# A change to a kernel

A Trainium2 kernel in Tile. Each change is traced through the code before it is run; then its result is given, and at the end why.

## The reference

~~~python
import jax, jax.numpy as jnp
from jax import lax
import numpy as np
D_MODEL = 4096
BATCH = 1
SEQ = 256
DEPTH = 1
N_BRANCHES = 2
POOL_WIDTH = D_MODEL // 2
CONV_WIDTH = D_MODEL // 2
POOL_WINDOWS = (2, 4, 8, 16)
N_POOL_GROUPS = len(POOL_WINDOWS)
POOL_GROUP_DIM = POOL_WIDTH // N_POOL_GROUPS
CONV_K = 3
NORM_EPS = 1e-6
SPLIT_SIZES = (POOL_WIDTH, POOL_WIDTH, CONV_WIDTH, CONV_WIDTH, CONV_WIDTH, CONV_WIDTH,
               N_BRANCHES * D_MODEL)
PROJ_WIDTH = sum(SPLIT_SIZES)
SPLIT_POINTS = tuple(int(v) for v in np.cumsum(SPLIT_SIZES)[:-1])
kernel_name = "hybrid_pool_shortconv_gated_merge"
def rmsnorm(x, w):
    xf = x.astype(jnp.float32)
    y = xf * lax.rsqrt(jnp.mean(xf * xf, axis=-1, keepdims=True) + NORM_EPS)
    return (y * w.astype(jnp.float32)).astype(x.dtype)
def causal_multiscale_pool(u, pool_w, pool_scale):
    b, s, _ = u.shape
    ug = u.reshape(b, s, N_POOL_GROUPS, POOL_GROUP_DIM).astype(jnp.float32)
    cs = lax.cumsum(ug, axis=1)
    cs_pad = jnp.concatenate([jnp.zeros((b, 1, N_POOL_GROUPS, POOL_GROUP_DIM), jnp.float32), cs], axis=1)
    t1 = jnp.arange(1, s + 1, dtype=jnp.float32)
    pooled = []
    for g, w in enumerate(POOL_WINDOWS):
        upper = cs_pad[:, 1:, g]
        lower = jnp.concatenate([jnp.zeros((b, w - 1, POOL_GROUP_DIM), jnp.float32),
                                 cs_pad[:, : s + 1 - w, g]], axis=1)
        count = jnp.minimum(t1, jnp.float32(w))[None, :, None]
        pooled.append((upper - lower) / count - ug[:, :, g])
    pooled = jnp.stack(pooled, axis=2).astype(u.dtype)
    mixed = jnp.einsum('bsgc,gcd->bsgd', pooled, pool_w)
    return mixed.reshape(b, s, POOL_WIDTH) * pool_scale
def causal_gated_shortconv(u, b_gate, c_gate, conv_w, conv_b):
    s = u.shape[1]
    v = c_gate * u
    vpad = jnp.pad(v, ((0, 0), (CONV_K - 1, 0), (0, 0)))
    y = conv_b + sum(conv_w[k] * vpad[:, k:k + s] for k in range(CONV_K))
    return b_gate * y
def setup_inputs(seed: int = 0) -> dict:
    key = jax.random.key(seed)
    ks = jax.random.split(key, 11)
    d = D_MODEL
    x = jax.random.normal(ks[0], (BATCH, SEQ, d), jnp.float32)
    norm_w = 1.0 + 0.02 * jax.random.normal(ks[1], (DEPTH, d), jnp.float32)
    w_in = jax.random.normal(ks[2], (DEPTH, d, PROJ_WIDTH), jnp.float32) * d ** -0.5
    pool_w = jax.random.normal(ks[3], (DEPTH, N_POOL_GROUPS, POOL_GROUP_DIM, POOL_GROUP_DIM), jnp.float32) * POOL_GROUP_DIM ** -0.5
    pool_scale = 1.0 + 0.1 * jax.random.normal(ks[4], (DEPTH, POOL_WIDTH), jnp.float32)
    conv_w = jax.random.normal(ks[5], (DEPTH, CONV_K, CONV_WIDTH), jnp.float32) * CONV_K ** -0.5
    conv_b = 0.02 * jax.random.normal(ks[6], (DEPTH, CONV_WIDTH), jnp.float32)
    gate_b = 0.02 * jax.random.normal(ks[7], (DEPTH, N_BRANCHES, d), jnp.float32)
    w_branch = jax.random.normal(ks[8], (DEPTH, N_BRANCHES, POOL_WIDTH, d), jnp.float32) * POOL_WIDTH ** -0.5
    w_out = jax.random.normal(ks[9], (DEPTH, d, d), jnp.float32) * d ** -0.5
    final_norm_w = 1.0 + 0.02 * jax.random.normal(ks[10], (d,), jnp.float32)
    return {"x": x, "norm_w": norm_w, "w_in": w_in, "pool_w": pool_w,
            "pool_scale": pool_scale, "conv_w": conv_w, "conv_b": conv_b,
            "gate_b": gate_b, "w_branch": w_branch, "w_out": w_out,
            "final_norm_w": final_norm_w}
def reference(x, norm_w, w_in, pool_w, pool_scale, conv_w, conv_b, gate_b, w_branch, w_out, final_norm_w):
    b, s, d = x.shape
    for l in range(DEPTH):
        h = rmsnorm(x, norm_w[l])
        proj = jnp.einsum('bsd,de->bse', h, w_in[l])
        u_p, z_p, u_c, b_c, c_c, z_c, g_logit = jnp.split(proj, SPLIT_POINTS, axis=-1)
        y_pool = causal_multiscale_pool(u_p, pool_w[l], pool_scale[l]) * jax.nn.silu(z_p)
        y_conv = causal_gated_shortconv(u_c, b_c, c_c, conv_w[l], conv_b[l]) * jax.nn.silu(z_c)
        ys = jnp.stack([y_pool, y_conv], axis=2)
        br = jnp.einsum('bsnc,ncd->bsnd', ys, w_branch[l])
        gates = jax.nn.sigmoid(g_logit.reshape(b, s, N_BRANCHES, d) + gate_b[l])
        merged = jnp.sum(gates * br, axis=2)
        x = x + jnp.einsum('bsd,de->bse', merged, w_out[l])
    return rmsnorm(x, final_norm_w)
_drawn_inputs = setup_inputs
def setup_inputs(seed=0):
    import zlib
    import numpy as np
    out = dict(_drawn_inputs(seed))
    spreads = {}
    factors = {'norm_w': 3.857, 'conv_b': 40.237, 'gate_b': 8.0, 'final_norm_w': 8.125, 'pool_scale': 8.0}
    for name, (base, spread) in spreads.items():
        noise = np.random.default_rng([zlib.crc32(name.encode()), seed]).standard_normal(out[name].shape)
        drawn = base * np.exp(spread * noise) if base else spread * noise
        out[name] = __import__('jax').numpy.asarray(drawn.astype(out[name].dtype))
    for name, factor in factors.items():
        out[name] = (out[name] * factor).astype(out[name].dtype)
    return out
~~~

## The kernel

This version passes the check below. Parts that the changes do not touch are left out, as marked.

~~~python
from collections import deque
from contextlib import ExitStack
import concourse.bass as bass
import concourse.tile as tile
from concourse import mybir
from concourse.masks import make_identity
from concourse._compat import with_exitstack
F32 = mybir.dt.float32
F32R = mybir.dt.float32r
BF16 = mybir.dt.bfloat16
AF = mybir.ActivationFunctionType
ALU = mybir.AluOpType
P = 128
T = 256
D = 4096
HALF = D // 2
NU = 1024
NH = 512
EPS = 1e-6
WINDOWS = (2, 4, 8, 16)
KB = 256
NP_X, NS_X = 10, 6
NP_Y, NS_Y = 6, 2
RING = 60
NRAW = 3
AHEAD = 3
TICK = 6
WARM = 10
TAIL = 3
@with_exitstack
def hybrid_block(ctx: ExitStack, tc: tile.TileContext, x, norm_w, w_in, pool_w, pool_scale,
# ... lines 32 to 36 left out
    def act(dst, src, func=AF.Copy, **kw):
        return pin(nc.scalar.activation(dst, src, func, **kw))
    def tt(dst, a, b, op):
        return pin(nc.vector.tensor_tensor(out=dst, in0=a, in1=b, op=op))
    def mul(dst, a, b):
        return tt(dst, a, b, ALU.mult)
    def add(dst, a, b):
        return tt(dst, a, b, ALU.add)
    def sub(dst, a, b):
        return tt(dst, a, b, ALU.subtract)
    def stt(dst, a, s, b, op0, op1, **kw):
        return pin(nc.vector.scalar_tensor_tensor(out=dst, in0=a, scalar=s, in1=b, op0=op0, op1=op1, **kw))
    def load(dst, src):
        return pin(nc.sync.dma_start(dst, src))
    def move(dst, src):
        return pin(nc.gpsimd.dma_start(dst, src))
    const = ctx.enter_context(tc.tile_pool(name="const", bufs=1))
    PSUM = bass.MemoryType.PSUM
    psum = ctx.enter_context(tc.tile_pool(name="psum", bufs=1, space=PSUM))
    dram = ctx.enter_context(tc.tile_pool(name="dram", bufs=1, space=bass.MemoryType.DRAM))
    def sb(name, shape, dt=F32):
        return const.tile(shape, dt, name=name)
# ... lines 59 to 61 left out
    R = sb("R", [P, 2, NU])
    E = sb("E", [P, 2, NU])
    Y = sb("Y", [P, 2, NU])
    V = sb("V", [P, 2, NH])
# ... lines 66 to 73 left out
    PE0 = psum.tile([P, 2, NH], F32, name="sums0")
    PE1 = [psum.tile([P, NH], F32, name=f"sums1{n}") for n in range(2)]
    PF = [psum.tile([P, NH], F32, name=f"shared{i}") for i in range(4)]
    gates_d = dram.tile([2, 4, P, 2, NU], F32, name="gates_d")
    y_d = dram.tile([2, 2, P, 4, 2, T], F32, name="y_d")
    m_d = dram.tile([4, P, 4, 2, T], F32, name="m_d")
    z_d = dram.tile([2, P, 2, NU], F32, name="z_d")
    o_d = dram.tile([3, P, 2, NU], F32, name="o_d")
    xrows = xf.rearrange("(t p) d -> p t d", p=P)
    xhome = (R, E, Y, R)
    def xs(a, b, t=None):
        q = xhome[a // NU]
        s = slice(a % NU, (b - 1) % NU + 1)
        return q[:, :, s] if t is None else q[:, t, s]
    def load_x(a, b, queue=None):
        pin((queue or nc.sync).dma_start(xs(a, b), xrows[:, :, a:b]))
    opening = ExitStack()
    ctx.enter_context(opening)
    op = opening.enter_context(tc.tile_pool(name="opening", bufs=1))
# ... lines 93 to 95 left out
    def p_slot(i):
        return arena[:, 4 * KB * i:4 * KB * (i + 1)].rearrange("p (a k t c) -> p a k t c", a=2, k=2, t=2)
    def s_slot(i):
        o = 4 * KB * NP_X + 7 * KB * i
        return arena[:, o:o + 7 * KB].rearrange("p (a o c) -> p a o c", a=2, o=7)
    def sp_slot(i):
        o = 4 * KB * NP_X + 7 * KB * i
        return arena[:, o:o + 4 * KB].rearrange("p (a k t c) -> p a k t c", a=2, k=2, t=2)
    Q3, Q5, Q6, Q7, A12, A22, A11, A21 = range(8)
    class Operand:
        def __init__(self, kind, view, region):
            self.kind, self.view, self.region = kind, view, region
            self.ready = False
    busy = {}
    class Ring:
        def __init__(self, size):
            self.size, self.head, self.live = size, 0, []
        def alloc(self, n):
            at = self.head if self.head + n <= self.size else 0
            for a, m, _ in self.live:
                if at < a + m and a < at + n:
                    return None
            if at == 0 and self.head + n > self.size and any(a >= self.head for a, _, _ in self.live):
                return None
            block = [at, n, False]
            self.live.append(block)
            self.head = at + n
            return block
        def release(self, block):
            block[2] = True
            while self.live and self.live[0][2]:
                self.live.pop(0)
    rg = Ring(RING)
    def piece(block, off, n):
        o = (block[0] + off) * KB
        return ring[:, o:o + n * KB]
    class Step:
        def __init__(self, unit, kind, src=None, op=None, **kw):
            self.unit, self.kind, self.src, self.op = unit, kind, src, op
            self.__dict__.update(kw)
            self.raw = None
            self.pre = []
        def micros(self):
            r = None if self.src is None else self.raw
            def both(block):
                self.h = piece(block, 0, 8).rearrange("p (k n) -> p k n", k=2)
                self.l = piece(block, 8, 8).rearrange("p (k n) -> p k n", k=2)
                self.block = block
                q = r.rearrange("p (k n) -> p k n", k=2)
                if self is steps[0]:
                    for k in range(2):
                        act(self.h[:, k], q[:, k])
                        sub(self.l[:, k], q[:, k], self.h[:, k].bitcast(F32))
                else:
                    act(self.h, q)
                    sub(self.l, q, self.h.bitcast(F32))
            if self.kind in "PN":
                return self.pre + [(16, None, both)]
            if self.kind == "S":
                q = r.rearrange("p (i n) -> p i n", i=4)
                tv = V
                def sums(_):
                    add(tv, q[:, 0:1].to_broadcast([P, 2, NH]), q[:, 1:3])
                def direct(block):
                    self.bd = block
                    self.dh = piece(block, 0, 6).rearrange("p (i n) -> p i n", i=3)
                    self.dl = piece(block, 6, 6).rearrange("p (i n) -> p i n", i=3)
                    act(self.dh, q[:, 1:4])
                    add(q[:, 0], tv[:, 0], q[:, 2])
                    sub(self.dl, q[:, 1:4], self.dh.bitcast(F32))
                    add(q[:, 1], q[:, 0], q[:, 3])
                def t13(block):
                    self.b13 = block
                    self.h13 = piece(block, 0, 4).rearrange("p (i n) -> p i n", i=2)
                    self.l13 = piece(block, 4, 4).rearrange("p (i n) -> p i n", i=2)
                    act(self.h13, tv)
                    sub(self.l13, tv, self.h13.bitcast(F32))
                def t24(block):
                    self.b24 = block
                    self.h24 = piece(block, 0, 4).rearrange("p (i n) -> p i n", i=2)
                    self.l24 = piece(block, 4, 4).rearrange("p (i n) -> p i n", i=2)
                    act(self.h24, q[:, 0:2])
                    sub(self.l24, q[:, 0:2], self.h24.bitcast(F32))
                return self.pre + [(0, None, sums), (12, None, direct), (8, None, t13), (8, None, t24)]
            if self.kind == "B":
                def parts(block):
                    self.block = block
                    self.h = piece(block, 0, 8).rearrange("p (t n) -> p t n", t=2)
                    self.l = piece(block, 8, 8).rearrange("p (t n) -> p t n", t=2)
                    act(self.h, R)
                    sub(self.l, R, self.h.bitcast(F32))
                return [(16, lambda: self.unit.flags.get("base"), parts)]
            if self.kind == "M":
                g = self.g
                e = E.rearrange("p a n -> p (a n)")[:, g * 1024:(g + 1) * 1024].rearrange(
                    "p (k t) -> p k t", k=4)
                def weights(block):
                    self.bw = block
                    self.h = piece(block, 0, 8).rearrange("p (k n) -> p k n", k=4)
                    self.l = piece(block, 8, 8).rearrange("p (k n) -> p k n", k=4)
                    q = r.rearrange("p (k n) -> p k n", k=4)
                    act(self.h, q)
                    sub(self.l, q, self.h.bitcast(F32))
                def pooled(block):
                    self.ba = block
                    self.ah = piece(block, 0, 4).rearrange("p (k t) -> p k t", k=4)
                    self.al = piece(block, 4, 4).rearrange("p (k t) -> p k t", k=4)
                    act(self.ah, e)
                    sub(self.al, e, self.ah.bitcast(F32))
                return [(16, None, weights), (8, lambda: self.unit.flags.get(f"pooled{g}"), pooled)]
        def groups(self):
            gs = []
            if self is steps[0]:
                for k in range(2):
                    for i in range(3):
                        for t in range(2):
                            for n in range(2):
                                cs = slice(n * NH, (n + 1) * NH)
                                ah, al = self.op.standing(k, t)
                                h, l = self.h[:, k, cs], self.l[:, k, cs]
                                gs.append([("E", t, n), [((ah, h), (al, h), (ah, l))[i]], None])
                gs[-1][2] = [self.block]
            elif self.kind in "PN":
                for t in self.toks:
                    for n in self.halves:
                        cs = slice(n * NH, (n + 1) * NH)
                        mm = {"E": [], "F": []}
                        for k in range(2):
                            ah, al = self.op.standing(k, t)
                            h, l = self.h[:, k, cs], self.l[:, k, cs]
                            mm["F" if self.kind == "N" and k == 0 else "E"] += [(ah, h), (ah, l), (al, h)]
                        gs += [[(b, t, n), mm[b], None] for b in "FE" if mm[b]]
                if self.final:
                    gs[-1][2] = [self.block]
            elif self.kind == "S":
                prods = {"M1": (A11, self.dh, self.dl, 0, ("F", 0, 0)),
                         "N3": (Q3, self.dh, self.dl, 1, ("E", 0, 0)),
                         "M2": (A12, self.dh, self.dl, 2, ("E", 0, 1)),
                         "N5": (Q5, self.h13, self.l13, 0, ("F", 0, 1)),
                         "N7": (Q7, self.h13, self.l13, 1, ("F", 1, 0)),
                         "N6": (Q6, self.h24, self.l24, 0, ("F", 1, 1)),
                         "N4": (A22, self.h24, self.l24, 1, ("E", 1, 1))}
                order = ("N3", "M2", "N4", "M1", "N5", "N7", "N6") if self.closing else (
                    "M1", "N3", "M2", "N5", "N7", "N6", "N4")
                v = self.op.view
                left = {id(self.bd): [self.bd, 3], id(self.b13): [self.b13, 2], id(self.b24): [self.b24, 2]}
                which = {"M1": self.bd, "N3": self.bd, "M2": self.bd, "N5": self.b13, "N7": self.b13,
                         "N6": self.b24, "N4": self.b24}
                for nm in order:
                    o, h, l, i, bank = prods[nm]
                    mm = [(v[:, 0, o], h[:, i]), (v[:, 0, o], l[:, i]), (v[:, 1, o], h[:, i])]
                    e = left[id(which[nm])]
                    e[1] -= 1
                    gs.append([bank, mm, [e[0]] if e[1] == 0 else None])
            return gs
    class Unit:
        def __init__(self, name, src, seq, ops, epi, scaled=False, before=None, dst=None):
            self.name, self.scaled, self.before, self.epi, self.dst = name, scaled, before, epi, dst or R
            self.flags = {}
            self.steps = []
            for kind, i in seq:
                if kind in "PSN":
                    self.steps.append(Step(self, kind, src(i).rearrange("(k p) n -> p k n", p=P), ops[i],
                                           toks=(0, 1), halves=(0, 1), final=True, closing=False))
                elif kind == "B":
                    self.steps.append(Step(self, "B", band=i))
                elif kind == "M":
                    self.steps.append(Step(self, "M", pw[i].rearrange("(k p) n -> p k n", p=P), g=i % 2))
            self.s = any(st.kind == "S" for st in self.steps)
            self.n = any(st.kind == "N" for st in self.steps)
            main = [st for st in self.steps if st.kind in "PSN"]
            if main[-1].kind == "S":
                main[-1].closing = True
            self.total, self.seen = {}, {}
            for st in main:
                if st.kind in "PN":
                    for t in range(2):
                        for n in range(2):
                            for k in "FE":
                                b = (k, t, n)
                                more = (6 if k == "E" else 0) if st.kind == "P" else 3
                                self.total[b] = self.total.get(b, 0) + more
                else:
                    for b in (("F", 0, 0), ("E", 0, 0), ("E", 0, 1), ("F", 0, 1), ("F", 1, 0), ("F", 1, 1),
                              ("E", 1, 1)):
                        self.total[b] = self.total.get(b, 0) + 3
        def closed(self, *banks):
            return all(self.seen.get(b, 0) == self.total.get(b, 0) for b in banks)
    SHARED = [("F", t, n) for t in range(2) for n in range(2)]
    def bank_of(b):
        kind, t, n = b
        return PF[2 * t + n] if kind == "F" else PE1[n] if t else PE0[:, n]
    def shared(i):
        return PF[i]
    def evacuate(u, t):
        dst = E if u.s or u.n else u.dst
        kw = dict(scale=rin[:, t:t + 1]) if u.scaled else {}
        if t == 0:
            act(dst[:, t], PE0.rearrange("p n c -> p (n c)"), **kw)
        else:
            for n in range(2):
                act(dst[:, t, n * NH:(n + 1) * NH], PE1[n], **kw)
    def join(u):
        u.flags["joined"] = True
        def q(t, n):
            return u.dst[:, t, n * NH:(n + 1) * NH]
        act(q(0, 1), shared(0))
        add(q(1, 0), q(0, 1), shared(3))
        add(q(1, 1), q(1, 0), shared(2))
        sub(q(0, 0), shared(1), q(1, 0))
        sub(q(1, 0), q(0, 0), shared(2))
    def combine(u):
        d = u.dst
        if u.s:
            if not u.flags.get("joined"):
                join(u)
            add(d, d, E)
        elif u.n:
            for i in range(4):
                cs = slice((i % 2) * NH, (i % 2 + 1) * NH)
                add(d[:, i // 2, cs], shared(i), E[:, i // 2, cs])
        u.flags["base"] = True
    def transposes(src, done):
        items = []
        for j in range(4):
            def f(j=j):
                for i in range(2):
                    for t in range(2):
                        c = (2 * j + i) * P
                        pin(nc.tensor.transpose(shared(j)[:, i * T + t * P:i * T + (t + 1) * P],
                                                src[:, t, c:c + P], ident))
                done(j)
            items.append(f)
        return items
    def pairs(items):
        return [lambda a=a, b=b: (a(), b()) for a, b in zip(items[::2], items[1::2])]
    def put(dst, src):
        for k in range(2):
            move(dst[:, :, 1 - k], src.rearrange("p (q k) t -> p q k t", k=2)[:, :, k])
    def chan(tile_):
        return tile_.rearrange("p a n -> p (a n)").rearrange("p (b t) -> p b t", t=T)
    def bankview(j):
        return shared(j).rearrange("p (b t) -> p b t", t=T)
    def gap(n):
        return [None] * n
    def sigmoid_mul():
        return gap(4) + [lambda: act(E, R, AF.Sigmoid)] + gap(1) + [lambda: mul(R, R, E)]
    units = []
    def make_ops(np_, ns_, p_regions, s_regions):
        ops = []
        for i in range(np_):
            r = p_regions[i]
            v = p_slot(r[1]) if r[0] == "p" else sp_slot(r[1])
            ops.append(Operand("P", v, r))
        for i in range(ns_):
            ops.append(Operand("S", s_slot(s_regions[i][1]), s_regions[i]))
        return ops
    def standing_p(o):
        return lambda k, t: (o.view[:, 0, 1 - k, t], o.view[:, 1, 1 - k, t])
# ... lines 355 to 362 left out
        o.standing = standing_p(o)
    def sequence(np_, ns_):
        ps, ss = list(range(np_)), list(range(np_, np_ + ns_))
        seq = [("P", ps.pop(0)) for _ in range(np_ - max(ns_ - 1, 0) if ns_ else np_)]
        while ss:
            seq.append(("S", ss.pop(0)))
            if ps:
                seq.append(("P", ps.pop(0)))
        return seq
    def spread_sequence(np_, ns_):
        ps, ss = list(range(np_)), list(range(np_, np_ + ns_))
        n = np_ + ns_
        at = {2 + (n - 3) * i // ns_ for i in range(ns_)}
        return [("S", ss.pop(0)) if i in at else ("P", ps.pop(0)) for i in range(n)]
# ... lines 377 to 380 left out
    def in_unit(name, col, epi, seq=None, **kw):
        def src(i):
            return win[2 * i * P:(2 * i + 2) * P, col:col + NU]
        units.append(Unit(name, src, seq or seq_x, x_ops, epi, scaled=True, **kw))
        return units[-1]
    def conv_units(c, first=False):
        base = 2 * HALF + c * NU
        def c_epi(u):
            items = gap(1) + [lambda: mul(R, R, Y)] + gap(8)
            def taps(j):
                v, y = bankview(j), chan(Y)
                for i in range(2):
                    b = 2 * j + i
                    kb = 8 * c + b
                    act(y[:, b], v[:, i], AF.Identity, scale=par[:, 32 + kb:33 + kb], bias=par[:, 48 + kb:49 + kb])
                for i in range(2):
                    b = 2 * j + i
                    kb = 8 * c + b
                    for s in (1, 2):
                        col = 16 * (2 - s) + kb
                        stt(y[:, b, s:], v[:, i, 0:T - s], par[:, col:col + 1], y[:, b, s:], ALU.mult, ALU.add)
# ... lines 402 to 404 left out
        def gate(j):
            y = chan(Y)[:, 2 * j:2 * j + 2]
            mul(y, bankview(j), y)
        def z_epi(u):
            return sigmoid_mul() + [lambda: move(z_d[c], R)]
        def b_epi(u):
            return [lambda: move(E, z_d[c])] + gap(6) + [lambda: mul(R, R, E)] + gap(4) + transposes(R, gate) + [
                lambda: put(y_d[1, c], chan(Y))]
# ... lines 413 to 416 left out
    def pool_units(c):
        def z_epi(u):
            return sigmoid_mul() + [
                lambda: move(E[:, 0], pool_scale[0, None, c * NU:(c + 1) * NU].to_broadcast([P, NU]))
            ] + gap(5) + [lambda: mul(Y, R, E[:, 0:1].to_broadcast([P, 2, NU]))]
        in_unit(f"pz{c}", HALF + c * NU, z_epi)
        in_unit(f"pu{c}", c * NU, lambda u: [])
        return units[-1]
    def make_bands(c):
        if c == 0:
            pool = bands_open.enter_context(tc.tile_pool(name="bands", bufs=1))
            band_pool.update(cnt=pool.tile([P, 2], F32, name="cnt"),
                             bands=pool.tile([P, 2, T], F32R, name="bands"),
                             edge=pool.tile([P, 2, P], F32R, name="edge"),
                             ic=pool.tile([P, 16], F32, name="ic"))
# ... lines 432 to 453 left out
    def band_sums(st):
        c = st.band
        for b in range(8):
            g = b // 4
            o = shared(b // 2)[:, (b % 2) * T:(b % 2 + 1) * T]
            cs = slice(b * P, (b + 1) * P)
            bands, edge = band_pool["bands"], band_pool["edge"]
            pin(nc.tensor.matmul(o, st.h[:, 0, cs], bands[:, g], start=True, stop=False))
            pin(nc.tensor.matmul(o, st.l[:, 0, cs], bands[:, g], start=False, stop=False))
            pin(nc.tensor.matmul(o[:, P:T], st.h[:, 1, cs], edge[:, g], start=False, stop=False))
            pin(nc.tensor.matmul(o[:, P:T], st.l[:, 1, cs], edge[:, g], start=False, stop=True))
        rg.release(st.block)
        e = chan(E)
        for i in range(2):
            w = WINDOWS[2 * c + i]
            for j in (2 * i, 2 * i + 1):
                act(e[:, 2 * j:2 * j + 2], bankview(j), scale=1.0 / w)
                mul(e[:, 2 * j:2 * j + 2, 0:w - 1], bankview(j)[:, :, 0:w - 1],
                    band_pool["ic"][:, None, 0:w - 1].to_broadcast([P, 2, w - 1]))
            st.unit.flags[f"pooled{i}"] = True
    def mix(st):
        g = st.g
        for t in range(2):
            o = shared(2 * g + t)
            ts = slice(t * P, (t + 1) * P)
            for k in range(4):
                for i, (a, b) in enumerate(((st.ah, st.h), (st.ah, st.l), (st.al, st.h))):
                    pin(nc.tensor.matmul(o, a[:, k, ts], b[:, k], start=(k, i) == (0, 0), stop=(k, i) == (3, 2)))
        rg.release(st.bw)
        rg.release(st.ba)
        cs = slice(g * NH, (g + 1) * NH)
        for t in range(2):
            mul(R[:, t, cs], shared(2 * g + t), Y[:, t, cs])
        if g == 1:
            c = st.c
            def copy(j):
                act(chan(E)[:, 2 * j:2 * j + 2], bankview(j))
            queue.extend(gap(3) + transposes(R, copy) + [lambda: put(y_d[0, c], chan(E))])
    def gate_unit(n, c, before=None):
        def start():
            if before:
                before()
            move(Y[:, 0], gate_b[0, n, None, c * NU:(c + 1) * NU].to_broadcast([P, NU]))
        def epi(u):
            return gap(2) + [lambda: add(R, R, Y[:, 0:1].to_broadcast([P, 2, NU]))] + gap(3) + [
                lambda: act(R, R, AF.Sigmoid), lambda: move(gates_d[n, c], R)]
        return in_unit(f"g{n}_{c}", 6 * HALF + n * D + c * NU, epi,
                       seq=seq_even if (n, c) != (0, 0) else None, before=start)
    def branch_unit(n, c):
        def epi(u):
            if n == 0:
                return gap(2) + [lambda: mul(Y, R, Y)]
            items = [lambda: move(E, gates_d[n, c])] + gap(7)
            def copy(j):
                act(chan(Y)[:, 2 * j:2 * j + 2], bankview(j))
            return items + [lambda: mul(R, R, E), None, lambda: add(R, R, Y)] + gap(5) + pairs(
                transposes(R, copy)) + [
                lambda: c < 3 and put(m_d[c], chan(Y)), lambda: merged.update({c: now[0] + (STORED if c < 3 else 0)})]
        def src(i):
            return wbr[n][2 * i * P:(2 * i + 2) * P, c * NU:(c + 1) * NU]
# ... lines 514 to 518 left out
        cs = slice(c * NU, (c + 1) * NU)
        def start():
            move(Y[:, 0], final_norm_w[None, cs].to_broadcast([P, NU]))
        def epi(u):
            def square():
                for t in range(2):
                    act(E[:, t], R[:, t], AF.Square, accum_out=ossq[:, t, c:c + 1])
            return [lambda: move(E, xrows[:, :, cs])] + gap(10) + [lambda: add(R, R, E)] + gap(3) + [
                square, lambda: mul(R, R, Y[:, 0:1].to_broadcast([P, 2, NU])), lambda: move(o_d[c], R)]
        def src(i):
            return wout[2 * i * P:(2 * i + 2) * P, cs]
# ... lines 530 to 536 left out
    def fill_p(o, src):
        act(o.view[:, 0], src)
        sub(o.view[:, 1], src, o.view[:, 0].bitcast(F32))
        o.ready = True
    def sums_s(st):
        sub(st[:, Q5], st[:, A21], st[:, A22])
        sub(st[:, Q6], st[:, Q5], st[:, A11])
        sub(st[:, Q7], st[:, A11], st[:, A21])
        add(st[:, Q3], st[:, A12], st[:, Q6])
    def fill_s(o, st):
        sums_s(st)
        act(o.view[:, 0], st[:, 0:7])
        sub(o.view[:, 1], st[:, 0:7], o.view[:, 0].bitcast(F32))
        o.ready = True
# ... lines 551 to 571 left out
        def __init__(self, o, src, free, ready):
            self.o, self.free, self.ready, self.src = o, free, ready, src
            self.at = self.st = None
        def fetch(self, st):
            self.at, self.st = now[0], st
            move(st[:, 4:8].rearrange("p o c -> p (o c)"), self.src)
        def fill(self):
            if self.o.kind == "P":
                fill_p(self.o, self.st[:, 4:8].rearrange("p (k t) c -> p k t c", k=2))
            else:
                fill_s(self.o, self.st)
    class Direct:
        def __init__(self, o, src, free, ready):
            self.o, self.free, self.ready, self.src = o, free, ready, src
            self.at, self.st = None, None
        def fill(self):
            fill_direct(self.o, self.src)
    fills = deque()
    now = [0]
    LANDING, STORED = 6, 7
    def pop_fill(force=False):
        now[0] += 1
        if fills and fills[0].free():
# ... lines 595 to 607 left out
        st = next((q for q in stages if not any(q is u for u in used)), None)
        if st is not None:
            nxt.fetch(st)
    def later(o, src, free, ready):
        fills.append(Fill(o, src, free, ready))
    conv_units(0, first=True)
# ... lines 614 to 626 left out
    def insert(u, c, owner):
        main = u.steps
        b = Step(owner, "B", band=c)
        ms = [Step(owner, "M", pw[2 * c + g].rearrange("(k p) n -> p k n", p=P), g=g, c=c) for g in range(2)]
# ... lines 631 to 634 left out
        while ssteps:
            seq.append(ssteps.pop(0))
            if rest:
                seq.append(rest.pop(0))
        seq += rest
        for s in main:
            s.closing = False
        if seq[-1].kind == "S":
            seq[-1].closing = True
        u.steps = seq
    for c in range(2):
        i = units.index(with_band[c])
        insert(units[i + 1], c, units[i])
    steps = [s for u in units for s in u.steps]
    for u in units:
        for s in u.steps:
            s.host = u
    last = units[-1]
    assert all(s.kind == "P" for s in last.steps[-TAIL:])
    tail = last.steps[-TAIL:]
    def uses(o):
        return sum(1 for s in steps if s.op is o)
    for o in x_ops + y_ops[0] + y_ops[1] + m_ops:
        o.left = uses(o)
    def freed(prev):
        return lambda: prev is None or prev.left == 0
    by_region = {o.region: o for o in x_ops}
    rows = op.tile([P, P], F32, name="rows")
    ones = op.tile([P, P], F32, name="ones")
    rbc = op.tile([P, T], F32, name="rbc")
    std = op.tile([P, P], F32, name="std")
    extra = ring[:, (RING - NS_X) * KB:].rearrange("p (j a c) -> p j a c", j=NS_X, a=2) if NS_X else None
    rg.size = RING - NS_X
    warm = op.tile([P, 2 * P], BF16, name="warm")
    pin(nc.vector.memset(warm, 0.0))
    make_identity(nc, ident)
    pin(nc.gpsimd.memset(ones, 1.0))
    def warm_up(n):
        for _ in range(n):
            pin(nc.tensor.matmul(shared(3)[:, 0:2 * P], warm[:, 0:P], warm, start=True, stop=True))
    warm_up(WARM)
    rows_n = op.tile([32, P], F32, name="rows_n")
# ... lines 677 to 679 left out
    def params():
        pin(nc.tensor.transpose(shared(2)[:, 0:32], rows_n, ident[0:32, 0:32]))
        act(par_n, shared(2)[:, 0:32])
    def conv_params():
        pin(nc.tensor.transpose(shared(3)[:, 0:64], rows[0:64, :], ident[0:64, 0:64]))
        act(par, shared(3)[:, 0:64])
    def rstd_of(q, r, name):
        a = q.shape[1]
        m = sb(f"{name}_m", [P, a])
        s = sb(f"{name}_s", [P, a])
        pin(nc.vector.tensor_reduce(out=m, in_=q, axis=mybir.AxisListType.X, op=ALU.add))
        pin(nc.vector.tensor_scalar(out=m, in0=m, scalar1=1.0 / D, scalar2=EPS, op0=ALU.mult, op1=ALU.add))
        act(s, m, AF.Sqrt)
        pin(nc.vector.reciprocal(out=r, in_=s))
        mul(m, m, r)
        stt(m, m, -0.5, r, ALU.mult, ALU.mult)
        stt(r, m, 1.5, r, ALU.add, ALU.mult)
    def square(c):
        for t in range(2):
            sl = xs(c * NH, (c + 1) * NH, t)
            junk = sa[:, 4 * t:4 * t + 4].rearrange("p o c -> p (o c)")
            if t == 0:
                act(junk, sl, AF.Square, accum_out=ssq[:, t, c:c + 1])
            else:
                stt(junk, sl, 1.0, sl, ALU.mult, ALU.mult, accum_out=ssq[:, t, c:c + 1])
    def diagonals():
        for t, q in enumerate((rows, std)):
            pin(nc.vector.tensor_scalar(out=q, in0=ident, scalar1=rin[:, t:t + 1], scalar2=None, op0=ALU.mult))
    def spread():
        for t, q in enumerate((rows, std)):
            pin(nc.tensor.matmul(shared(2)[:, t * P:(t + 1) * P], ones, q, start=True, stop=True))
    def spread_out():
        pin(nc.vector.tensor_copy(rbc, shared(2)[:, 0:T]))
        pin(nc.vector.reciprocal(out=std, in_=rbc[:, 0:P]))
    def turn(p):
        b = shared(p % 2 + (2 if p >= NP_X else 0))
        for k in range(2):
            for t in range(2):
                a = (2 * p + k) * P
                pin(nc.tensor.transpose(b[:, k * T + t * P:k * T + (t + 1) * P], xs(a, a + P, t), ident))
        return b.rearrange("p (k t) -> p k t", k=2)
    def col(p, k):
        return par_n[:, 2 * p + k:2 * p + k + 1]
    def x_direct(p):
        o = x_ops[p]
        b = turn(p)
        for k in range(2):
            act(o.view[:, 0, 1 - k], b[:, k].rearrange("p (t c) -> p t c", t=2), scale=col(p, k))
        for k in range(2):
            stt(o.view[:, 1, 1 - k], b[:, k].rearrange("p (t c) -> p t c", t=2), col(p, k),
                o.view[:, 0, 1 - k].bitcast(F32), ALU.mult, ALU.subtract)
        o.ready = True
    def x_stage(j):
        p = NP_X + j
        b = turn(p)
        for k in range(2):
            act(xs(2 * p * P, 2 * (p + 1) * P, k), b[:, k], scale=col(p, k))
    early = (sa, V.rearrange("p i n -> p (i n)").rearrange("p (o c) -> p o c", o=8))
    def x_sums(j):
        p = NP_X + j
        st = early[j % 2]
        a = xs(2 * p * P, 2 * (p + 1) * P)
        for k in range(2):
            o = A11 if k == 0 else A12
            mul(st[:, o:o + 2].rearrange("p t c -> p (t c)"), a[:, k], rbc)
        sums_s(st)
        mul(st[:, Q3], st[:, Q3], std)
    def x_fill(j):
        p = NP_X + j
        o, st = x_ops[p], early[j % 2]
        act(st[:, A12:A12 + 2].rearrange("p t c -> p (t c)"), xs(2 * p * P, 2 * (p + 1) * P)[:, 1])
        act(o.view[:, 0], st[:, 0:7])
        act(extra[:, j, 0], st[:, A21])
        sub(o.view[:, 1], st[:, 0:7], o.view[:, 0].bitcast(F32))
        sub(extra[:, j, 1], st[:, A21], extra[:, j, 0].bitcast(F32))
        o.ready = True
    for j in range(NS_X):
        o = x_ops[NP_X + j]
        o.standing = lambda k, t, o=o, j=j: (
            (extra[:, j, 0], extra[:, j, 1]) if (k, t) == (0, 1) else
            tuple(o.view[:, a, {(0, 0): A11, (1, 0): A12, (1, 1): A22}[k, t]] for a in range(2)))
    def before(i, fn, *args):
        steps[i].pre.append((0, None, lambda _: fn(*args)))
    def norm():
        rstd_of(ssq, rin, "rin")
    squares = {2: (0,), 3: (1,), 4: (5, 4), 5: (2,), 6: (6, 3), 7: (7,)}
    staged = {9: 5, 10: 5, 11: 6, 12: 7, 13: 8, 14: 8, 15: 9}
    for i in range(len(units[0].steps) + 2):
        if i < NP_X:
            before(i, x_direct, i)
        for c in squares.get(i, ()):
            before(i, square, c)
        if i == 4:
# ... lines 773 to 786 left out
        if 10 <= i < 10 + NS_X:
            before(i, x_sums, i - 10)
    loaded = [s for s in steps if s.src is not None]
    for i, s in enumerate(loaded):
        s.load_index = i
    state = dict(limit=0, nl=0, np=0, micros=None, prepared=0, now=0, mm=0)
    queue = deque()
    def issue_load(s):
        i = s.load_index
        r = raw[:, i % NRAW]
        if s.kind == "M":
            load(r.rearrange("p (k n) -> p k n", k=4), s.src)
        elif i == 0:
            for k in range(2):
                load(r.rearrange("p (k n) -> p k n", k=2)[:, k], s.src[:, k])
        else:
            load(r.rearrange("p (k n) -> p k n", k=2), s.src)
        s.raw = r
    def pump():
        while True:
            moved = False
            nl = state["nl"]
            if nl < len(loaded) and (nl < NRAW or loaded[nl - NRAW].prepared):
                issue_load(loaded[nl])
                state["nl"] += 1
                if nl < 3:
                    for a, b in (((T, NH),), ((NH, NU),), ((NU, 2 * NU), (2 * NU, 3 * NU)))[nl]:
                        load_x(a, b)
                moved = True
            i = state["np"]
            if i < len(steps) and i <= state["limit"]:
                s = steps[i]
                if s.src is None or s.raw is not None:
                    if state["micros"] is None:
                        state["micros"] = deque(s.micros())
                    if state["micros"]:
                        size, guard, fn = state["micros"][0]
                        if guard is None or guard():
                            block = rg.alloc(size) if size else True
                            if block is not None:
                                state["micros"].popleft()
                                fn(block)
                                moved = True
                    if not state["micros"]:
                        s.prepared = True
                        state["micros"] = None
                        state["np"] += 1
                        moved = True
            if not moved:
                return
    for s in steps:
        s.prepared = False
    def tick():
        if queue:
            f = queue.popleft()
            if f:
                f()
        pop_fill()
    def multiply(u, st, group):
        b, mm, release = group
        ps = bank_of(b)
        for lhs, rhs in mm:
            n = u.seen.get(b, 0)
            pin(nc.tensor.matmul(ps, lhs, rhs, start=n == 0, stop=n == u.total[b] - 1))
            u.seen[b] = n + 1
        for block in release or ():
            rg.release(block)
        state["mm"] += len(mm)
    def after_group(u, b):
        if b[0] == "E" and u is not last:
            t = b[1]
            if u.closed(("E", t, 0), ("E", t, 1)) and not u.flags.get(f"e{t}"):
                u.flags[f"e{t}"] = True
                evacuate(u, t)
        while state["mm"] >= TICK:
            state["mm"] -= TICK
            tick()
        state["limit"] = state["now"] + min(AHEAD, state["now"] + 1)
        pump()
# ... lines 866 to 876 left out
    def order_of(seq):
        return [i for _, i in seq]
    def queue_fills():
        for n in range(2):
            for i in order_of(seq_y):
                o = y_ops[n][i]
                later(o, y_d[n, i // 4][:, i % 4].rearrange("p k t -> p (k t)"), freed(o.prev), lambda: True)
        for i in order_of(seq_x):
            o = m_ops[i]
# ... lines 886 to 904 left out
        gs = st.groups()
# ... lines 906 to 910 left out
    for u in units:
# ... lines 912 to 917 left out
        if u is last_x:
            bands_open.close()
            more = ctx.enter_context(tc.tile_pool(name="more", bufs=1))
            stages.append(more.tile([P, 8, P], F32, name="sb"))
# ... lines 922 to 924 left out
        for st in u.steps:
# ... lines 926 to 944 left out
    def unpark(c):
        i = last_raw + c
        parked[c] = raw[:, i % NRAW].rearrange("p (t n) -> p t n", t=2)
        load(parked[c], o_d[c])
    lead = last.steps[:-TAIL]
    combined = False
    for st in lead:
# ... lines 952 to 975 left out
    def finish_half(t, n):
        cs = slice(n * NH, (n + 1) * NH)
        add(R[:, t, cs], bank_of(("E", t, n)), R[:, t, cs])
        act(V[:, n], R[:, t, cs], AF.Square, accum_out=ossq[:, t, 3 + n:4 + n])
        mul(E[:, t, cs], R[:, t, cs], Y[:, 0, cs])
# ... lines 981 to 1004 left out
_INS = ["x", "norm_w", "w_in", "pool_w", "pool_scale", "conv_w", "conv_b", "gate_b", "w_branch",
        "w_out", "final_norm_w"]
_OUTS = [((1, 256, 4096), "float32")]
def kernel(**inputs):
# ... lines 1009 to 1015 left out
    for name in _INS:
        a = _np.ascontiguousarray(inputs[name])
        arrays[f"in_{name}_dram"] = a
        args.append(nc.dram_tensor(f"in_{name}_dram", a.shape, _mybir.dt.from_np(a.dtype), kind="ExternalInput").ap())
    for i, (shape, dtype) in enumerate(_OUTS):
        dt = _mybir.dt.from_np(_np.dtype(dtype))
        args.append(nc.dram_tensor(f"out_{i}_dram", shape, dt, kind="ExternalOutput").ap())
# ... lines 1023 to 1027 left out
~~~

## The check

Each version is built for the chip and then run in the instruction-level simulator with its race detector on. The run must end, and the outputs must be finite and agree with the reference within bounds. A version can fail by a data race, a semaphore race, a deadlock, NaN or inf, wrong values, a read of memory that it has not written, or a refusal by the build. The simulator fills memory that was never written with NaN and refuses most reads of bytes that still belong to an earlier tile. Tile gives a tile its slot at its first write; tiles of one tag take their slots in the order in which the code first writes them, while other ready work may be reordered; a deadlock over slots is found when the kernel is built.

## Change 1, to the kernel above

~~~diff
--- before.py
+++ after.py
@@ -21,7 +21,7 @@
 KB = 256
 NP_X, NS_X = 10, 6
 NP_Y, NS_Y = 6, 2
-RING = 60
+RING = 56
 NRAW = 3
 AHEAD = 3
 TICK = 6
@@ -112,18 +112,24 @@
             self.size, self.head, self.live = size, 0, []
         def alloc(self, n):
             at = self.head if self.head + n <= self.size else 0
-            for a, m, _ in self.live:
+            for a, m, _, _ in self.live:
                 if at < a + m and a < at + n:
                     return None
-            if at == 0 and self.head + n > self.size and any(a >= self.head for a, _, _ in self.live):
+            if at == 0 and self.head + n > self.size and any(a >= self.head for a, *_ in self.live):
                 return None
-            block = [at, n, False]
+            block = [at, n, 0, n]
             self.live.append(block)
             self.head = at + n
             return block
-        def release(self, block):
-            block[2] = True
+        def release(self, block, n):
+            block[2] += n
             while self.live and self.live[0][2]:
+                first = self.live[0]
+                first[0] += first[2]
+                first[1] -= first[2]
+                first[2] = 0
+                if first[1]:
+                    break
                 self.live.pop(0)
     rg = Ring(RING)
     def piece(block, off, n):
@@ -134,23 +140,22 @@
             self.unit, self.kind, self.src, self.op = unit, kind, src, op
             self.__dict__.update(kw)
             self.raw = None
+            self.ending = False
             self.pre = []
         def micros(self):
             r = None if self.src is None else self.raw
-            def both(block):
-                self.h = piece(block, 0, 8).rearrange("p (k n) -> p k n", k=2)
-                self.l = piece(block, 8, 8).rearrange("p (k n) -> p k n", k=2)
-                self.block = block
-                q = r.rearrange("p (k n) -> p k n", k=2)
-                if self is steps[0]:
-                    for k in range(2):
-                        act(self.h[:, k], q[:, k])
-                        sub(self.l[:, k], q[:, k], self.h[:, k].bitcast(F32))
-                else:
-                    act(self.h, q)
-                    sub(self.l, q, self.h.bitcast(F32))
+            def half(n):
+                def f(block):
+                    self.blocks[n] = block
+                    self.h[n] = piece(block, 0, 4).rearrange("p (k n) -> p k n", k=2)
+                    self.l[n] = piece(block, 4, 4).rearrange("p (k n) -> p k n", k=2)
+                    q = r.rearrange("p (k n) -> p k n", k=2)[:, :, n * NH:(n + 1) * NH]
+                    act(self.h[n], q)
+                    sub(self.l[n], q, self.h[n].bitcast(F32))
+                return f
             if self.kind in "PN":
-                return self.pre + [(16, None, both)]
+                self.blocks, self.h, self.l = [None] * 2, [None] * 2, [None] * 2
+                return self.pre + [(8, None, half(0)), (8, None, half(1))]
             if self.kind == "S":
                 q = r.rearrange("p (i n) -> p i n", i=4)
                 tv = V
@@ -158,22 +163,22 @@
                     add(tv, q[:, 0:1].to_broadcast([P, 2, NH]), q[:, 1:3])
                 def direct(block):
                     self.bd = block
-                    self.dh = piece(block, 0, 6).rearrange("p (i n) -> p i n", i=3)
-                    self.dl = piece(block, 6, 6).rearrange("p (i n) -> p i n", i=3)
+                    d = piece(block, 0, 12).rearrange("p (i a n) -> p i a n", i=3, a=2)
+                    self.dh, self.dl = d[:, :, 0], d[:, :, 1]
                     act(self.dh, q[:, 1:4])
                     add(q[:, 0], tv[:, 0], q[:, 2])
                     sub(self.dl, q[:, 1:4], self.dh.bitcast(F32))
                     add(q[:, 1], q[:, 0], q[:, 3])
                 def t13(block):
                     self.b13 = block
-                    self.h13 = piece(block, 0, 4).rearrange("p (i n) -> p i n", i=2)
-                    self.l13 = piece(block, 4, 4).rearrange("p (i n) -> p i n", i=2)
+                    t = piece(block, 0, 8).rearrange("p (i a n) -> p i a n", i=2, a=2)
+                    self.h13, self.l13 = t[:, :, 0], t[:, :, 1]
                     act(self.h13, tv)
                     sub(self.l13, tv, self.h13.bitcast(F32))
                 def t24(block):
                     self.b24 = block
-                    self.h24 = piece(block, 0, 4).rearrange("p (i n) -> p i n", i=2)
-                    self.l24 = piece(block, 4, 4).rearrange("p (i n) -> p i n", i=2)
+                    t = piece(block, 0, 8).rearrange("p (i a n) -> p i a n", i=2, a=2)
+                    self.h24, self.l24 = t[:, :, 0], t[:, :, 1]
                     act(self.h24, q[:, 0:2])
                     sub(self.l24, q[:, 0:2], self.h24.bitcast(F32))
                 return self.pre + [(0, None, sums), (12, None, direct), (8, None, t13), (8, None, t24)]
@@ -206,27 +211,27 @@
         def groups(self):
             gs = []
             if self is steps[0]:
-                for k in range(2):
+                for n in range(2):
                     for i in range(3):
                         for t in range(2):
-                            for n in range(2):
-                                cs = slice(n * NH, (n + 1) * NH)
+                            for k in range(2):
                                 ah, al = self.op.standing(k, t)
-                                h, l = self.h[:, k, cs], self.l[:, k, cs]
+                                h, l = self.h[n][:, k], self.l[n][:, k]
                                 gs.append([("E", t, n), [((ah, h), (al, h), (ah, l))[i]], None])
-                gs[-1][2] = [self.block]
+                    gs[-1][2] = [(self.blocks[n], 8)]
             elif self.kind in "PN":
-                for t in self.toks:
-                    for n in self.halves:
-                        cs = slice(n * NH, (n + 1) * NH)
-                        mm = {"E": [], "F": []}
-                        for k in range(2):
-                            ah, al = self.op.standing(k, t)
-                            h, l = self.h[:, k, cs], self.l[:, k, cs]
-                            mm["F" if self.kind == "N" and k == 0 else "E"] += [(ah, h), (ah, l), (al, h)]
-                        gs += [[(b, t, n), mm[b], None] for b in "FE" if mm[b]]
-                if self.final:
-                    gs[-1][2] = [self.block]
+                order = [(t, n) for n in self.halves for t in self.toks]
+                if self.ending:
+                    order = [(t, n) for t in self.toks for n in self.halves]
+                for t, n in order:
+                    mm = {"E": [], "F": []}
+                    for k in range(2):
+                        ah, al = self.op.standing(k, t)
+                        h, l = self.h[n][:, k], self.l[n][:, k]
+                        mm["F" if self.kind == "N" and k == 0 else "E"] += [(ah, h), (ah, l), (al, h)]
+                    gs += [[(b, t, n), mm[b], None] for b in "FE" if mm[b]]
+                    if self.final and t == self.toks[-1]:
+                        gs[-1][2] = [(self.blocks[n], 8)]
             elif self.kind == "S":
                 prods = {"M1": (A11, self.dh, self.dl, 0, ("F", 0, 0)),
                          "N3": (Q3, self.dh, self.dl, 1, ("E", 0, 0)),
@@ -238,15 +243,15 @@
                 order = ("N3", "M2", "N4", "M1", "N5", "N7", "N6") if self.closing else (
                     "M1", "N3", "M2", "N5", "N7", "N6", "N4")
                 v = self.op.view
-                left = {id(self.bd): [self.bd, 3], id(self.b13): [self.b13, 2], id(self.b24): [self.b24, 2]}
-                which = {"M1": self.bd, "N3": self.bd, "M2": self.bd, "N5": self.b13, "N7": self.b13,
-                         "N6": self.b24, "N4": self.b24}
+                left = {}
                 for nm in order:
                     o, h, l, i, bank = prods[nm]
                     mm = [(v[:, 0, o], h[:, i]), (v[:, 0, o], l[:, i]), (v[:, 1, o], h[:, i])]
-                    e = left[id(which[nm])]
-                    e[1] -= 1
-                    gs.append([bank, mm, [e[0]] if e[1] == 0 else None])
+                    block = {"M": self.bd, "N": self.bd}[nm[0]] if nm in ("M1", "N3", "M2") else (
+                        self.b13 if nm in ("N5", "N7") else self.b24)
+                    left[id(block)] = left.get(id(block), 0) + 4
+                    done = left[id(block)] == block[3]
+                    gs.append([bank, mm, [(block, block[3] if self.closing else 4)] if done or not self.closing else None])
             return gs
     class Unit:
         def __init__(self, name, src, seq, ops, epi, scaled=False, before=None, dst=None):
@@ -462,7 +467,7 @@
             pin(nc.tensor.matmul(o, st.l[:, 0, cs], bands[:, g], start=False, stop=False))
             pin(nc.tensor.matmul(o[:, P:T], st.h[:, 1, cs], edge[:, g], start=False, stop=False))
             pin(nc.tensor.matmul(o[:, P:T], st.l[:, 1, cs], edge[:, g], start=False, stop=True))
-        rg.release(st.block)
+        rg.release(st.block, 16)
         e = chan(E)
         for i in range(2):
             w = WINDOWS[2 * c + i]
@@ -479,8 +484,8 @@
             for k in range(4):
                 for i, (a, b) in enumerate(((st.ah, st.h), (st.ah, st.l), (st.al, st.h))):
                     pin(nc.tensor.matmul(o, a[:, k, ts], b[:, k], start=(k, i) == (0, 0), stop=(k, i) == (3, 2)))
-        rg.release(st.bw)
-        rg.release(st.ba)
+        rg.release(st.bw, 16)
+        rg.release(st.ba, 8)
         cs = slice(g * NH, (g + 1) * NH)
         for t in range(2):
             mul(R[:, t, cs], shared(2 * g + t), Y[:, t, cs])
@@ -652,6 +657,8 @@
     last = units[-1]
     assert all(s.kind == "P" for s in last.steps[-TAIL:])
     tail = last.steps[-TAIL:]
+    for u in units:
+        u.steps[-1].ending = True
     def uses(o):
         return sum(1 for s in steps if s.op is o)
     for o in x_ops + y_ops[0] + y_ops[1] + m_ops:
@@ -797,8 +804,9 @@
         if s.kind == "M":
             load(r.rearrange("p (k n) -> p k n", k=4), s.src)
         elif i == 0:
-            for k in range(2):
-                load(r.rearrange("p (k n) -> p k n", k=2)[:, k], s.src[:, k])
+            for n in range(2):
+                cs = slice(n * NH, (n + 1) * NH)
+                load(r.rearrange("p (k n) -> p k n", k=2)[:, :, cs], s.src[:, :, cs])
         else:
             load(r.rearrange("p (k n) -> p k n", k=2), s.src)
         s.raw = r
@@ -849,8 +857,8 @@
             n = u.seen.get(b, 0)
             pin(nc.tensor.matmul(ps, lhs, rhs, start=n == 0, stop=n == u.total[b] - 1))
             u.seen[b] = n + 1
-        for block in release or ():
-            rg.release(block)
+        for block, n in release or ():
+            rg.release(block, n)
         state["mm"] += len(mm)
     def after_group(u, b):
         if b[0] == "E" and u is not last:
~~~

### Trace

**Step 1. The hunks in order.**
- `RING = 56`: the ring shrinks by four pieces, and `rg.size = RING - NS_X` falls from 54 to 50 during the opening.
- `Ring`: a block becomes `[at, n, released, total]`, and `release(block, n)` frees the front of a block.
- `micros`: P/N steps take two blocks of 8, one per column half. S blocks interleave h and l per product.
- `groups`: the step-0 order, P/N order, releases and `ending` change.
- S: releases become 4 per product, or the whole block when closing.
- `band_sums`, `mix`: release counts 16, 16, 8.
- `ending` is set on each unit's last step.
- `issue_load`: load 0 is split by columns instead of by k.
- `multiply`: unpacks `(block, n)`.

**Step 2. Ring arithmetic.** Could a partial release free live bytes? `first[0] += first[2]` frees from the front, so releases inside a block must come in layout order. For a non-closing S the order is `"M1", "N3", "M2", "N5", "N7", "N6", "N4"`. In `bd` the indices are 0, 1, 2; in `b13`, N5=0 and N7=1; in `b24`, N6=0 and N4=1. One index occupies `(i a n)` = 2·512 = 1024 floats = 4·KB, so exactly 4 pieces, holding both h and l of that product. The three matmuls of the product are issued before `rg.release` in `multiply`. First trip: `bd=[0,12,0,12]`; after M1 `[4,8,0,12]`, after N3 `[8,4,0,12]`, after M2 the size is 0 and the block is popped.

**Step 3. Closing S.** The order is N3, M2, N4, M1, N5, N7, N6, which breaks layout order. Here a release is attached only where `done` holds, with `block[3]` pieces. `left` reaches 12 for `bd` at M1, 8 for `b13` at N7 and 8 for `b24` at N6. `block[3]` is never mutated, so the whole block goes at its last use. N4 is not done for `b24`, whose count is then 4, so nothing is freed early.

**Step 4. Blocks that are not in front.** If a later block is released first, `block[2]` accumulates; the `while` applies it when that block comes to the front. An ending P releases `blocks[0]` at (1,0) and `blocks[1]` at (1,1), in FIFO order. `piece` reads the mutable `block[0]`, so is it ever called after a release? Every call sits in a micro that runs straight after `alloc`, before the block's first product exists. The views keep fixed offsets thereafter.

**Step 5. Reuse of freed pieces.** `after_group` calls `pump`, which may now write the freed pieces while the same S step still has products to issue. The remaining products read other indices, outside the new block. The new `act`/`sub` on those bytes are traced after the matmuls that read them, and Tile generates the wait for that write-after-read on one tile. No wait in the code was removed.

**Step 6. Does the ring still hold what is needed?** The largest single step is S, 12+8+8=28, against 50 or 56. M takes 16+8 and P 8+8. Steps allocate in order, so when a step becomes current only it and later steps can be live, and later ones cannot allocate ahead of it. At size 50 with head 36: 12 lands at 36–48, then 8 at 0 and 8 at 8. The wrap condition `any(a >= self.head ...)` compares 36 with head 48 and passes.

The tail may need three P steps live together, six blocks of 8. All sizes are multiples of 4. With head 0 mod 8, seven slots fit in 56. With head 4, the slots are 4, 12, 20, 28, 36, 44, which is six. With head 12, five fit up to 52 and one at 0–8. With head 20, four up to 52 and two at 0–16. Six always fit once the lead is released, so this suspicion closes.

**Step 7. Half blocks and step 0.** `half(n)` takes `q[:, :, n*NH:(n+1)*NH]`, `[P,2,512]` strided, into a contiguous `[P,2,512]` of 4 pieces; the l part uses pieces 4–8. `groups` reads `self.h[n][:, k]`, `[P,512]`, under the same names. Load 0 now writes columns 0–511 of both k and then 512–1023. Together they cover all 2048 floats, and each half reads what its own DMA wrote.

For step 0, each bank (t,n) gets i=3 times k=2, six matmuls, matching `total` 6 per P step. The product set is still (ah,h), (al,h), (ah,l) for both k. The release line is inside `for n`, after the last (i,t,k), so `blocks[0]` is freed after its last reader.

**Step 8. Accumulation flags.** `start=n == 0` follows `u.seen` per bank. Does the new bank order let one start clear another group? PE0 is `[P,2,NH]`, two banks, and PE1 and PF are one bank each, so each (kind,t,n) owns a 2 KiB bank. The Trainium skill's PSUM page confines the clear to the bank of the output. A middle P goes (0,0),(1,0),(0,1),(1,1); the ending P goes t-outer so bank pair t=0 closes first. `evacuate` depends on `u.closed`, so even a unit ending differently reads only closed banks. For N, F precedes E per (t,n), and the release is attached to E, the later group.

**Step 9. Operand legality.** `dh`, `dl`, `h13` and the others are now `[P,i,512]` with step 1024 along the partition, and dim 0 still steps one row. `act` on ScalarE and `sub` on VectorE take these SBUF patterns. `bitcast(F32)` keeps element size. A matmul operand such as `h[:, i]` is a contiguous 512, within the 512-column limit. The micros' order in S is unchanged, so `V` and `q[:,0]` keep their order of overwriting.

**Step 10. Other releases and views.** B allocates 16 and releases 16; M allocates 16 and 8 and releases the same. `self.block` survives for B. `extra` starts at piece 50 and holds 6·256 floats, exactly 6·2·128; `rg.size` 50 keeps allocations off it. The line restoring the size is not printed.

**Step 11. The tail.** `run_step` and the tail loop are left out, so how `toks`, `halves` and `final` are set there is unseen. If `final` is true only for the last quarter, `blocks[0]` of the tail stays live. After the tail no step allocates, so this costs nothing. `unpark` uses `raw`, not the ring.

**Step 12. Weighing.** No fault was found. The riskiest new access is a next-step write into the front of a partly consumed S block; it closes because the non-closing order matches the layout and `block[3] if self.closing else 4` keeps the other order whole. The remaining doubt is the unseen tail and run loop. The forecast is that the version passes.

Verdict before the run: it passes the check (chance of passing: 88 in 100).

### Result

The version passed the check.

## Why change 1 passed

A near version gave wrong values:

~~~text
output 0 (1, 256, 4096): relative error 5.542e-01 (under 2e-2 is asked for); farthest at (0, 65, 1849): -13.949136734008789 for 15.758485794067383
~~~

From that version to this one:

~~~diff
--- before.py
+++ after.py
@@ -22,5 +22,5 @@
 NP_X, NS_X = 10, 6
 NP_Y, NS_Y = 6, 2
-RING = 64
+RING = 56
 NRAW = 3
 AHEAD = 3
@@ -244,4 +244,5 @@
                     "M1", "N3", "M2", "N5", "N7", "N6", "N4")
                 v = self.op.view
+                left = {}
                 for nm in order:
                     o, h, l, i, bank = prods[nm]
@@ -249,5 +250,7 @@
                     block = {"M": self.bd, "N": self.bd}[nm[0]] if nm in ("M1", "N3", "M2") else (
                         self.b13 if nm in ("N5", "N7") else self.b24)
-                    gs.append([bank, mm, [(block, 4)]])
+                    left[id(block)] = left.get(id(block), 0) + 4
+                    done = left[id(block)] == block[3]
+                    gs.append([bank, mm, [(block, block[3] if self.closing else 4)] if done or not self.closing else None])
             return gs
     class Unit:
~~~

A release frees bytes only from the front of a block: `first[0] += first[2]`. The easiest place to break is the closing S step, whose order `"N3", "M2", "N4", "M1", "N5", "N7", "N6"` is not the layout order: in `bd` M1 is index 0, yet it comes after N3 and M2; in `b24` N6 is index 0 and follows N4.

The line that keeps it right is `[(block, block[3] if self.closing else 4)] if done or not self.closing else None`: a closing block goes whole, after its last product. The other order follows the layout, so 4 pieces per product are exact: 1024 floats, high and low parts together.

The near version has `[(block, 4)]` for every order. After N3 it frees the pieces of M1, and N4's early release frees those of N6 once `b24` reaches the front. `pump()`, called after each group, can then put a later step's operands there before M1 or N6 is issued. Tile orders accesses as the code traces them, so the matmul cleanly reads the newer operands: no race, finite values, and the reported error of 5.542e-01. The message names no product; M1 and N6 are the likely ones. The ring of 64 against 56 does not explain it. The deciding rule, front-first release, comes from the code.

On a chip. No chip run of this version is shown, and a pass in the simulator leaves that open.

The trace in hindsight. The forecast was right. Steps 2 and 3 decided it: the first shows that non-closing products are released in layout order, the second that a closing block is released whole at M1, N7 or N6. The near run confirms this as the real risk. Step 10 left the line restoring the ring size open, and step 11 the tail and `run_step`; the pass settles for the simulator that these unseen parts fit the new blocks. Step 6's need for six live half blocks in the tail was a guess about left-out lines, though its slot counts for 56 recount correctly.

To carry over. When a ring allocator starts freeing a block piece by piece from the front, check every order in which its parts are consumed against their layout, and free the block whole after its last use where the two differ.
